# A change to a kernel

A Trainium2 kernel in raw Bass. Each change is traced through the code before it is run; then its result is given, and at the end why.

## The inputs

From the reference program:

~~~python
D_MODEL = 1024
BATCH = 1
SEQ = 256
DEPTH = 2
CHUNK = 64
Q_BLOCK = 128
NORM_EPS = 1e-6
N_MIXERS = 2
N_GDN_LAYERS = (DEPTH + 1) // 2
N_MLA_LAYERS = DEPTH // 2
GDN_K_HEADS = D_MODEL // 128
GDN_V_HEADS = 2 * GDN_K_HEADS
GDN_HEAD_K = 128
GDN_HEAD_V = 128
GDN_CONV = 4
GDN_KEY_DIM = GDN_K_HEADS * GDN_HEAD_K
GDN_VAL_DIM = GDN_V_HEADS * GDN_HEAD_V
GDN_CONV_DIM = 2 * GDN_KEY_DIM + GDN_VAL_DIM
GDN_IN_DIM = GDN_CONV_DIM + GDN_VAL_DIM + 2 * GDN_V_HEADS
MLA_HEADS = D_MODEL // 128
MLA_Q_RANK = 3 * D_MODEL // 8
MLA_KV_RANK = D_MODEL // 4
MLA_NOPE = 128
MLA_ROPE = 64
MLA_V = 128
MLA_IN_DIM = MLA_Q_RANK + MLA_KV_RANK + MLA_ROPE
ROPE_BASE = 10000.0
D_FF = -(-8 * D_MODEL // (3 * 256)) * 256
HEAD_DIM = 64
ROPE_THETA = 10000.0
BLOCK = 128
NEG_INF = -1e30
DA_HEADS = D_MODEL // (2 * HEAD_DIM)
DA_QK = DA_HEADS * 2 * HEAD_DIM
DA_V = DA_HEADS * 2 * HEAD_DIM
WINDOW = 128
SW_HEADS = D_MODEL // HEAD_DIM
SW_KV_HEADS = 4
SW_GROUP = SW_HEADS // SW_KV_HEADS
def setup_inputs(seed=0):
    out = dict(first_inputs(seed))
    for name, value in second_inputs(seed + 1).items():
        if name != "x":
            out[name + "_2"] = value
    return out
def setup_inputs(seed=0):
    import zlib
    import numpy as np
    out = dict(_drawn_inputs(seed))
    spreads = {}
    factors = {'gdn_out_norm': 2.866,
     'mla_q_norm': 8.0,
     'mla_kv_norm': 6.503,
     'ffn_norm_2': 3.323,
     'da_q_norm_2': 5.159,
     'da_k_norm_2': 5.117,
     'da_subln_2': 3.762,
     'kv_norm_2': 8.0,
     'k_norm_2': 8.0,
     'sw_q_norm_2': 8.0,
     'sw_sinks_2': 24.132}
    for name, (base, spread) in spreads.items():
        noise = np.random.default_rng([zlib.crc32(name.encode()), seed]).standard_normal(out[name].shape)
        drawn = base * np.exp(spread * noise) if base else spread * noise
        out[name] = __import__('jax').numpy.asarray(drawn.astype(out[name].dtype))
    for name, factor in factors.items():
        out[name] = (out[name] * factor).astype(out[name].dtype)
    return out
~~~

## The kernel

This version passes the check below. Parts that the changes do not touch are left out, as marked.

~~~python
from contextlib import ExitStack
import math
import concourse.bass as bass
from concourse import mybir
F32 = mybir.dt.float32
F32R = mybir.dt.float32r
I32 = mybir.dt.int32
ALU = mybir.AluOpType
ACT = mybir.ActivationFunctionType
AX_X = mybir.AxisListType.X
P = 128
SEQ = 256
T = SEQ // P
D = 1024
KC = D // P
DFF = 2816
FT = DFF // P
HALF = 512
CHUNK = 64
EPS = 1e-6
KH, VH, GD = 8, 16, 128
QKV = (2 * KH + VH) * GD
VAL = VH * GD
QKV_TILES = QKV // P
TAPS = 4
GH = 4
GROUPS = VH // GH
GA = GH // 2
LEVELS = 7
LH, NOPE, ROPE = 8, 128, 64
# ... lines 31 to 36 left out
SPLIT = 2
# ... lines 38 to 60 left out
class Signals:
    def __init__(self, sem):
        self.x_loaded = sem("x_loaded")
        self.ident_loaded = sem("ident_loaded")
        self.consts_loaded = sem("consts_loaded")
# ... lines 66 to 79 left out
        self.hi = sem("hi")
# ... lines 81 to 90 left out
        self.tp_psum = sem("tp_psum")
# ... lines 92 to 96 left out
        self.silu_done = sem("silu_done")
        self.ba_abs = sem("ba_abs")
        self.ba_act = sem("ba_act")
        self.gl_ready = sem("gl_ready")
        self.gcum_psum = sem("gcum_psum")
        self.gcum_ready = sem("gcum_ready")
        self.eg_ready = sem("eg_ready")
        self.squares_done = sem("squares_done")
# ... lines 105 to 111 stand in the diff
        self.kt_ready = sem("kt_ready")
        self.vt_ready = sem("vt_ready")
        self.khT_psum = sem("khT_psum")
# ... lines 115 to 138 left out
        self.g_end = sem("g_end")
        self.z_silu = sem("z_silu")
        self.oss_inv = sem("oss_inv")
        self.oss_ready = sem("oss_ready")
        self.og_ready = sem("og_ready")
# ... lines 144 to 163 left out
        self.first, self.nk, self.pieces = first, nk, nk // 2
class FeedForward:
    def __init__(self, f, gu, down):
        self.f, self.gu, self.down = f, gu, down
# ... lines 168 to 171 left out
class Rounds:
    def __init__(self, sem, name, rounds, unroll, scale, mask, dv, steps):
        self.rounds, self.unroll, self.scale, self.mask, self.dv = rounds, unroll, scale, mask, dv
# ... lines 175 to 182 left out
        self.end = sem(f"{name}_end")
class Chain:
    def __init__(self, eng, sem):
        self.eng, self.sem, self.n, self.turn = eng, sem, 0, 0
# ... lines 187 to 190 left out
    def wait(self):
        self.eng.wait_ge(self.sem, self.turn + self.n)
# ... lines 193 to 195 left out
    def end(self, times):
        assert self.n - self.start == self.per, (self.n - self.start, self.per)
        self.n = self.start + times * self.per
        self.turn = 0
def turns(eng, count, body):
    whole = count // RING
    with eng.Fori(0, whole) as i:
        for j in range(RING):
            body(j, i)
    for j in range(count - whole * RING):
        body(j, whole)
def program(nc, a, out):
    with ExitStack() as ctx:
        def sb(name, cols, dt=F32, rows=P):
            return ctx.enter_context(nc.sbuf_tensor(name, [rows, cols], dt))
        def sem(name):
            return ctx.enter_context(nc.semaphore(name))
# ... lines 213 to 219 left out
        with ExitStack() as under:
            arena = under.enter_context(nc.sbuf_tensor("arena", [P, 12288], F32))
        parts = sb("parts", 12288, F32R)
        work = sb("work", 11648)
# ... lines 224 to 233 left out
        gfin, lam_row, alog, dtb, sinks = (vector(n) for n in ("final_norm", "da_lambda_2", "gdn_a_log", "gdn_dt_bias", "sw_sinks_2"))
        def view(region, at, *shape):
            n = 1
            for d in shape:
                n *= d
            flat = region[:, at:at + n]
            names = "abcd"[:len(shape)]
            if len(shape) == 1:
                return flat
            return flat.rearrange(f"p ({' '.join(names)}) -> p {' '.join(names)}",
                                  **{c: d for c, d in zip(names[1:], shape[1:])})
# ... lines 245 to 247 left out
        ident, ones = const("ident"), const("ones")
# ... lines 249 to 260 left out
        pieces = []
        def add(items):
            first = len(pieces)
# ... lines 264 to 270 left out
        GU = FT // 2
        def add_projection(w, nk):
            return Projection(add([piece(w, 2 * k, 2, 0, D) for k in range(nk // 2)]), nk)
        def add_ffn(f, wgu, wd):
            first = add([piece(wgu, 0, KC, m * DFF + c * 256, 256) for c in range(GU) for m in range(2)])
# ... lines 276 to 279 left out
        a_qkv = add([piece(a["gdn_w_in"], 0, KC, c * 256, 256) for c in range(16)])
        a_z = add(halves(a["gdn_w_in"], [(QKV + c0, n) for c0, n in of_width(4, HALF)]))
        a_gout = add_projection(a["gdn_w_out"], VH)
        ffns = [add_ffn(0, a["ffn_w_gate_up"][0], a["ffn_w_down"][0])]
        a_lat = add(halves(a["mla_w_in"], [(0, HALF), (HALF, LAT - HALF)]))
        a_qup = add([piece(a["mla_w_q_up"], 0, QR // P, c * 384, 384) for c in range(4)])
        a_kvup = add([piece(a["mla_w_kv_up"], 0, KVR // P, c * 1024, 1024) for c in range(2)])
        a_lout = add_projection(a["mla_w_out"], LH)
        ffns.append(add_ffn(1, a["ffn_w_gate_up"][1], a["ffn_w_down"][1]))
        a_da = add(halves(a["da_w_qkv"], of_width(6, HALF)))
        a_dout = add_projection(a["da_w_o"], 8)
        ffns.append(add_ffn(2, a["w_gate_up_2"][0], a["w_down_2"][0]))
        a_kv = add(halves(a["w_kv"], of_width(1, HALF)))
        a_swq = add(halves(a["sw_w_q"], of_width(2, HALF)))
        a_sout = add_projection(a["sw_w_o"], 8)
        ffns.append(add_ffn(3, a["w_gate_up_2"][1], a["w_down_2"][1]))
        PROJECTIONS = [pr.first for pr in (a_gout, ffns[0].down, a_lout, ffns[1].down, a_dout, ffns[2].down, a_sout,
                                           ffns[3].down)]
        STATS = 9
        aT = view(parts, 0, 2, FT, SEQ)
        sg = view(work, 0, 2, HALF)
        qkvT = view(arena, 0, QKV_TILES, SEQ)
        squares = view(arena, 8192, 2 * KH, SEQ)
        gd_o = view(arena, 8192, T, VAL)
        gd_z = view(arena, 0, T, VAL)
        gd_oT = view(parts, 0, 2, VH, SEQ)
        cv = view(work, 0, 4, 2, SEQ)
        cw = convw[:, :].rearrange("p (k t) -> p k t", k=TAPS)
        w_at = [0]
        def take(*shape):
            n = 1
            for d in shape:
                n *= d
            v = view(work, w_at[0], *shape)
# ... lines 314 to 316 left out
        g_qs = take(GA, SEQ)
        g_kt = take(T, GA, GD)
        g_khT = take(GA, SEQ)
        g_vt = take(T, GH, GD)
        g_qk = take(T, GH, P)
        g_d = take(T, GH, P)
        g_at = take(T, GH, P)
        g_as = take(2, T, GH, P)
        under_as = w_at[0] - 2 * T * GH * P
        g_vn, g_vd, g_s, g_r = (view(work, under_as + n * GH * GD, GH, GD) for n in range(4))
        g_x = take(T, GH, P)
        g_y = take(T, GH, P)
        g_p = take(T, GH, P)
        g_ks = g_y.rearrange("p t h n -> p (t h n)")[:, 0:GA * SEQ].rearrange("p (q n) -> p q n", q=GA)
        g_vs = g_p.rearrange("p t h n -> p (t h n)").rearrange("p (h n) -> p h n", h=GH)
        g_gu = g_qk
        ba = cell(T * 2 * VH).rearrange("p (t n) -> p t n", t=T)
# ... lines 334 to 338 left out
        tmp32 = [cell(T * VH).rearrange("p (t n) -> p t n", t=T) for _ in range(3)]
        rqk = cell(T * 2 * KH).rearrange("p (t n) -> p t n", t=T)
        oss = cell(T * VH).rearrange("p (t n) -> p t n", t=T)
# ... lines 342 to 385 left out
        def heads_of(t):
            return gd_o[:, t, :].rearrange("p (h n) -> p h n", n=GD)
        FINAL = 4
# ... lines 389 to 404 left out
        def split_high(act, n, i=0):
            if n >= len(pieces):
                return
            act.wait_ge(w_ready[n % RING], i * 16 + 16 * (n // RING + 1))
            if n >= SPLIT:
                act.wait_ge(s.piece_used, i * RING + (n - SPLIT + 1))
            nc.scalar.activation(piece_slot(w_high, n), piece_slot(ring, n), ACT.Copy).then_inc(s.w_hi, 1)
        def split_low(dve, n, i=0):
            if n >= len(pieces):
                return
            dve.wait_ge(s.w_hi, i * RING + (n + 1))
            nc.vector.tensor_tensor(piece_slot(w_low, n), piece_slot(ring, n), piece_slot(w_high, n).bitcast(F32),
                                    ALU.subtract).then_inc(s.w_lo, 1)
# ... lines 418 to 420 left out
        def add_transposes(fills, banks):
            base = sum(len(c.fills) for c in calls)
            split = len(fills[0][1][0][0].shape) == 3
            call = Transposes(fills, banks, base, sum(len(c.fills) for c in calls if c.splits >= 0) if split else -1)
            calls.append(call)
            return call
        def emptied(eng, g):
            eng.wait_ge(s.tp_a if g % 2 else s.tp_v, g // 2 + 1)
        def transposed(eng, call):
            end = call.base + len(call.fills) - 1
# ... lines 431 to 438 stand in the diff
                for src, col in ins:
                    rows, cols = src.shape[0], src.shape[1]
                    last = nc.tensor.transpose(bank[0:cols, col:col + rows], src, ident[0:rows, 0:rows])
                last.then_inc(s.tp_psum, 1)
        def empty_banks(eng, call, odd):
            for n, (_, outs) in enumerate(call.fills):
                g = call.base + n
                bank = B[call.banks[n % len(call.banks)]]
                if call.splits >= 0:
                    if odd:
                        eng.wait_ge(s.tp_psum, g + 1)
                        for dst, col, n_cols, by in outs:
                            last = nc.scalar.activation(dst[:, 0, :], bank[:, col:col + n_cols], ACT.Copy,
                                                        scale=1.0 if by is None else by)
                        last.then_inc(s.hi, 1)
                    else:
                        eng.wait_ge(s.hi, call.splits + n + 1)
# ... lines 456 to 491 left out
        tp_gd = add_transposes(pair_fills(lambda t, f: gd_o[:, t, f * P:(f + 1) * P], gd_oT, VH, gain("gdn_out_norm", 0)), [0, 1, 2, 3])
# ... lines 493 to 510 left out
        def ds(start, size):
            return bass.ds(start, size)
# ... lines 513 to 524 left out
        def _(pe):
            mm = nc.tensor.matmul
            def norm(k):
                m = TURN[k]
                for t in range(T):
                    pe.wait_ge(s.hn_a, 2 * m + t + 1)
                    if t:
                        pe.wait_ge(s.hn_v, m + 1)
                    for n, (ins, _) in enumerate(tp_norm[k].fills):
                        for src, col in ins[t::T]:
                            last = nc.tensor.transpose(B[n][:, col:col + P], src, ident)
                        if t:
                            last.then_inc(s.tp_psum, 1)
                transposed(pe, tp_norm[k])
# ... lines 539 to 575 left out
            def ffn(F):
# ... lines 577 to 582 left out
                projection(F.down, aT, lambda n: pe.wait_ge(s.ffn_act, F.f * GU + n + 3))
            def attention(A, q, k, v):
                def round_(u, g):
# ... lines 586 to 598 left out
                    pe.wait_ge(A.end, i + 1)
# ... lines 600 to 607 left out
                with pe.Fori(0, A.rounds // A.unroll) as g:
# ... lines 609 to 612 left out
            nc.tensor.transpose(B[0][:, 0:N_GAINS], work[0:N_GAINS, 0:P], ident[0:N_GAINS, 0:N_GAINS]).then_inc(s.table_psum, 1)
            nc.tensor.transpose(B[1][:, 0:P], work[:, P:2 * P], ident).then_inc(s.table_psum, 1)
            pe.wait_ge(s.table_ready, 2)
            norm(0)
            w = landed(pe, a_ba)
            for t in range(T):
                for k in range(KC):
                    last = mm3(B[4][:, t * 2 * VH:(t + 1) * 2 * VH], [hT[:, b, k, t * P:(t + 1) * P] for b in range(2)],
                               [w[b][:, k, :] for b in range(2)], k == 0, k == KC - 1)
            last.then_inc(s.piece_used, 1)
            def qkv(j, i):
                pe.wait_ge(s.conv_done, i * RING + (j + 1))
                tile_pair(B[j], a_qkv, j, i)
            turns(pe, 16, qkv)
            pe.wait_ge(s.consts_loaded, 16)
# ... lines 628 to 644 stand in the diff
                pe.wait_ge(s.gu_ready, g + 1)
                for t in range(T):
                    last = mm(B[3 + t][:, :], ones, g_gu[:, t, :, :].rearrange("p h n -> p (h n)"), start=True, stop=True)
                last.then_inc(s.gb_psum, 1)
                pe.wait_ge(s.kt_ready, g + 1)
                for t in range(T):
                    for q in range(GA):
# ... lines 652 to 657 stand in the diff
                        kT = g_khT[:, q, t * P:(t + 1) * P]
                        mm(B[6][:, at], kT, kT, start=True, stop=True)
                        last = mm(B[7][:, at], kT, g_qs[:, q, t * P:(t + 1) * P], start=True, stop=True)
                last.then_inc(s.kk_psum, 1)
                pe.wait_ge(s.y0_ready, g + 1)
                for t in range(T):
                    for h in range(GH):
# ... lines 665 to 667 left out
                for lv in range(1, LEVELS):
                    pe.wait_ge(s.as_ready, g * (LEVELS - 1) + lv)
                    for t in range(T):
                        if lv > 1:
                            pe.wait_ge(s.xy_ready, g * (2 * LEVELS - 2) + (2 * (lv - 2) + t + 1))
                        for h in range(GH):
                            last = mm(B[2 + t][:, h * P:(h + 1) * P], g_as[:, lv % 2, t, h, :], g_x[:, t, h, :], start=True, stop=True)
                        last.then_inc(s.p_psum, 1)
                    for t in range(T):
                        pe.wait_ge(s.p_ready, g * (2 * LEVELS - 2) + (2 * (lv - 1) + t + 1))
                        for h in range(GH):
# ... lines 679 to 685 left out
                def heads(bank, lhs, rhs, done):
                    for h in range(GH):
# ... lines 688 to 695 left out
                heads(4, lambda h: g_qs[:, h // 2, P:2 * P], lambda h: g_s[:, h, :], s.qs_psum)
                pe.wait_ge(s.r_ready, g + 1)
                heads(5, lambda h: g_y[:, 1, h, :], lambda h: g_r[:, h, :], s.u_psum)
                pe.wait_ge(s.vn1_ready, g + 1)
                heads(6, lambda h: g_qk[:, 1, h, :], lambda h: g_vn[:, h, :], s.o_psum)
            pe.wait_ge(s.g_end, GROUPS + 1)
# ... lines 702 to 709 stand in the diff
            ffn(ffns[0])
            norm(2)
            by_tokens(a_lat, HALF, lambda t: B[t])
            by_tokens(a_lat + 2, LAT - HALF, lambda t: B[2 + t])
# ... lines 714 to 761 left out
            pe.wait_ge(lat_rounds.end, LH // 2 + 1)
# ... lines 763 to 782 left out
            norm(6)
            ffn(ffns[2])
            norm(7)
            by_tokens(a_kv, HALF, lambda t: B[t], src=hT2)
            for c in range(2):
                by_tokens(a_swq + 2 * c, HALF, lambda t: B[2 + 2 * c + t])
            pe.wait_ge(s.sw_roped, 1)
            fill_banks(pe, tp_sq)
            transposed(pe, tp_sq)
            attention(sw_rounds,
                      lambda j, t: (at_q[64 * j:64 * j + 64, 0, t * P:(t + 1) * P],),
                      lambda j, t, g, u: (at_k[64 * j:64 * j + 64, 0:(t + 1) * P],),
                      lambda j, kt, g, u: w_v[:, kt, ds(g * HD, HD)])
            pe.wait_ge(sw_rounds.end, SW_HEADS // 2 + 1)
            fill_banks(pe, tp_so)
            transposed(pe, tp_so)
            projection(a_sout, at_oT)
            norm(8)
            ffn(ffns[3])
        @block.scalar
# ... lines 803 to 809 stand in the diff
                        act.wait_ge(s.x_ready, 2 * k + t - 1)
                    else:
                        act.wait_ge(s.x_loaded, 16)
                    f(hn[:, t, :], x[:, t, :], ACT.Square, accum_out=ssq[:, t:t + 1]).then_inc(s.sq_done, 1)
                    act.wait_ge(s.inv_done, 2 * k + t + 1)
                    f(rstd[:, t:t + 1], inv[:, t:t + 1], ACT.Sqrt).then_inc(s.rstd_done, 1)
                    if k == FINAL:
                        continue
# ... lines 818 to 823 stand in the diff
                def gate(j, i):
                    used(act, F.gu + j, i)
                    split_high(act, F.gu + j + SPLIT, i)
                    if j % 2 == 0:
                        pair = i * 2 + j // 2
                        act.wait_ge(s.ffn_act, pair + (F.f * GU + 1))
                        f(sg[:, j // 2, :], B[j][:, :], ACT.Silu).then_inc(s.ffn_sg, 1)
# ... lines 831 to 837 stand in the diff
                    for u in range(A.unroll):
                        i = g * A.unroll + u
                        act.wait_ge(A.max, i + 2)
                        for j in range(2):
                            if sink:
                                for t in range(T):
                                    n = 2 * j + t
                                    f(esink[:, n:n + 1], sink(i * 2 + j), ACT.Exp, bias=nmax[:, n:n + 1])
                            for t in range(T):
                                n = 2 * j + t
                                at = at_s[:, j, t * P:t * P + (t + 1) * P]
                                last = f(at, at, ACT.Exp, bias=nmax[:, n:n + 1], accum_out=esum[:, n:n + 1])
                            last.then_inc(A.exps, 1)
                        for j in range(2):
                            act.wait_ge(A.pT_psum, i * 2 + (j + 1))
                            f(at_pT[:, j, :], B[4 + j][:, 0:3 * P], ACT.Copy).then_inc(A.pT, 1)
            act.dma_start(consts[:, 0:P], a["consts"][:, 0:P]).then_inc(s.ident_loaded, 16)
            act.dma_start(work[0:N_GAINS, 0:P], a["gain_rows"]).then_inc(s.rows_loaded, 16)
            act.dma_start(work[:, P:2 * P], a["gdn_conv_w"].rearrange("k (t n) -> (k t) n", n=P)).then_inc(s.rows_loaded, 16)
            for n in range(SPLIT):
                split_high(act, n)
            act.dma_start(consts[:, P:N_CONST], a["consts"][:, P:N_CONST]).then_inc(s.consts_loaded, 16)
# ... lines 860 to 863 left out
            for n in range(4):
                f(seed[:, n:n + 1], seed[:, 8 + n:9 + n], ACT.Copy).then_inc(s.silu_done, 1)
            act.wait_ge(s.table_ready, 2)
            norm(0)
            act.wait_ge(s.angles, 1)
            for n, src in enumerate((turn_, ang)):
                for b in range(2):
# ... lines 871 to 876 stand in the diff
                act.wait_ge(s.conv_done, i * RING + (j + 5))
# ... lines 878 to 899 stand in the diff
                last.then_inc(s.vt_ready, 1)
                act.wait_ge(s.diff_ready, g + 1)
                f(g_d.rearrange("p t h n -> p (t h n)"), g_d.rearrange("p t h n -> p (t h n)"), ACT.Exp).then_inc(s.dexp_ready, 1)
                act.wait_ge(s.x0_psum, g + 1)
                for t in range(T):
                    last = f(g_x[:, t, :, :].rearrange("p h n -> p (h n)"), B[t][:, :], ACT.Copy)
                last.then_inc(s.x0_ready, 1)
                for lv in range(1, LEVELS):
                    for t in range(T):
                        act.wait_ge(s.p_psum, g * (2 * LEVELS - 2) + (2 * (lv - 1) + t + 1))
                        f(g_p[:, t, :, :].rearrange("p h n -> p (h n)"), B[2 + t][:, :], ACT.Copy).then_inc(s.p_ready, 1)
                act.wait_ge(s.s_psum, g + 1)
                f(g_s.rearrange("p h n -> p (h n)"), B[2][:, :], ACT.Copy).then_inc(s.s_ready, 1)
            act.wait_ge(s.g_end, GROUPS + 1)
            for n in range(8):
                used(act, a_z + n)
                split_high(act, a_z + n + SPLIT)
                if n % 2 == 0:
# ... lines 918 to 930 stand in the diff
                if n % 2 == 0:
                    continue
                at, cols = (0, HALF) if n == 1 else (HALF, LAT - HALF)
                for t in range(T):
                    own(f(l_cat[:, t, at:at + cols], B[n - 1 + t][:, 0:cols], ACT.Copy))
            own.wait()
            for t in range(T):
                own(f(scratch[:, 0:QR], l_cat[:, t, 0:QR], ACT.Square, accum_out=lss[:, t:t + 1]))
                own.wait()
                last = f(scratch[:, 0:KVR], l_cat[:, t, QR:QR + KVR], ACT.Square, accum_out=lss[:, T + t:T + t + 1])
# ... lines 941 to 945 left out
            f(lss, lss, ACT.Sqrt).then_inc(s.lss_ready, 1)
            act.wait_ge(s.latT_psum, 1)
            f(l_krT, B[5][:, SEQ:2 * SEQ], ACT.Copy)
            for dst, bank, at, by in latents():
                last = f(dst[:, 0, :], B[bank][:, at:at + SEQ], ACT.Copy, scale=by)
            last.then_inc(s.lat_hi, 1)
            for c in range(4):
                used(act, a_qup + c)
                split_high(act, a_qup + c + SPLIT)
                f(l_qnT[:, 2 * c:2 * c + 2, :].rearrange("p h n -> p (h n)"), B[c][:, :], ACT.Copy)
                for t in range(T):
                    at = (2 * (c // 2) + t) * P
                    last = f(l_qraw[:, t, 2 * c:2 * c + 2, :].rearrange("p h n -> p (h n)"), B[4 + c % 2][:, at:at + P], ACT.Copy)
                last.then_inc(s.qup_copied, 1)
            for c in range(2):
                used(act, a_kvup + c)
                split_high(act, a_kvup + c + SPLIT)
                for n in range(2):
                    m = 2 * c + n
                    f(l_knT[:, 2 * m:2 * m + 2, :].rearrange("p h n -> p (h n)"), B[[6, 7, 0, 1][m]][:, :], ACT.Copy).then_inc(s.kn_ready, 1)
            empty_banks(act, tp_qr, 1)
# ... lines 967 to 975 stand in the diff
                split_high(act, a_da + n + SPLIT)
                if n % 2:
                    for t in range(T):
                        f(d_qkv[:, t, (n // 2) * HALF:(n // 2 + 1) * HALF], B[(n - 1 + t) % 8][:, :], ACT.Copy).then_inc(s.da_copied, 1)
            act.wait_ge(s.hss_inv, 1)
            f(hss, hss, ACT.Sqrt).then_inc(s.hss_ready, 1)
            act.wait_ge(s.da_roped, 1)
            f(lam[:, 0:2], lam[:, 0:2], ACT.Exp).then_inc(s.lam_ready, 1)
            empty_banks(act, tp_dq, 1)
            attention(da_rounds)
            act.wait_ge(s.hss_inv, 2)
# ... lines 987 to 995 stand in the diff
                if n % 2 == 0:
                    continue
                for t in range(T):
                    if n == 1:
                        f(w_k[:, t, :, :].rearrange("p h n -> p (h n)"), B[t][:, 0:256], ACT.Copy)
                        f(w_v[:, t, :], B[t][:, 256:512], ACT.Copy).then_inc(s.sw_copied, 1)
                    else:
                        f(w_q[:, t, (n // 2 - 1) * HALF:(n // 2) * HALF], B[n - 1 + t][:, :], ACT.Copy).then_inc(s.sw_copied, 1)
            act.wait_ge(s.hss_inv, 3)
            f(hss[:, 0:40], hss[:, 0:40], ACT.Sqrt).then_inc(s.hss_ready, 1)
            empty_banks(act, tp_sq, 1)
# ... lines 1007 to 1013 stand in the diff
            v = nc.vector
            own = Chain(dve, s.dve_step)
            ts, tt, stt = v.tensor_scalar, v.tensor_tensor, v.scalar_tensor_tensor
            def norm(k, pr=None):
                for t in range(T):
                    if pr:
                        if t == 0:
                            dve.wait_ge(s.sums, PROJECTIONS.index(pr.first) + 1)
                        else:
                            used(dve, pr.first + pr.pieces - 1)
                        for h in range(2):
# ... lines 1025 to 1030 stand in the diff
                    own(ts(inv[:, t:t + 1], ssq[:, t:t + 1], 1.0 / D, EPS, ALU.mult, ALU.add))
                    own.wait()
                    v.reciprocal(inv[:, t:t + 1], inv[:, t:t + 1]).then_inc(s.inv_done, 1)
                if k == STATS:
                    return
                if k == FINAL:
                    for t in range(T):
                        dve.wait_ge(s.rstd_done, 2 * k + t + 1)
                        stt(x[:, t, :], x[:, t, :], rstd[:, t:t + 1], gfin, ALU.mult, ALU.mult).then_inc(s.x_ready, 1)
                    dve.wait_ge(s.x_ready, 2 * FINAL + 2)
                    split_low(dve, pr.first + pr.pieces - 1 + SPLIT)
                    return
                dve.wait_ge(s.rstd_done, 2 * k + 2)
                ts(hn[:, 1, HALF:D], x[:, 1, HALF:D], rstd[:, 1:2], None, ALU.mult).then_inc(s.hn_v, 1)
                if pr:
# ... lines 1046 to 1052 stand in the diff
                    used(dve, F.gu + j, i)
                    split_low(dve, F.gu + j + SPLIT, i)
                    if j % 2:
# ... lines 1056 to 1058 left out
                        tt(at, at, B[j][:, :], ALU.mult).then_inc(s.ffn_prod, 1)
                turns(dve, 2 * GU, product)
                projection(F.down)
            def attention(A, write, sink=None):
                with dve.Fori(0, A.rounds // A.unroll) as g:
                    for u in range(A.unroll):
# ... lines 1065 to 1068 left out
                        for j in range(2):
                            dve.wait_ge(A.scores, i * 2 + (j + 1))
                            own(stt(at_s[:, j, :], B[j][:, 0:3 * P], A.scale, A.mask, ALU.mult, ALU.add))
# ... lines 1072 to 1079 left out
                        ts(nmax, nmax, -1.0, None, ALU.mult).then_inc(A.max, 1)
# ... lines 1081 to 1090 left out
            def lengths(parts, d):
                at = 0
                for src, n in parts:
                    for t in range(T):
                        sq = scratch[:, 0:n * d].rearrange("p (g n) -> p g n", n=d)
# ... lines 1096 to 1102 left out
                v.reciprocal(hss[:, 0:at], hss[:, 0:at]).then_inc(s.hss_inv, 1)
# ... lines 1104 to 1138 left out
            v.memset(seed[:, 26:27], 0.0).then_inc(s.g_end, 1)
            for n, A in enumerate((lat_rounds, da_rounds, sw_rounds)):
                v.memset(seed[:, 4 + n:5 + n], 0.0).then_inc(A.max, 1)
                v.memset(seed[:, 27 + n:28 + n], 0.0).then_inc(A.end, 1)
            for n in range(SPLIT):
                split_low(dve, n)
# ... lines 1145 to 1148 left out
            ts(sub, sub, 1.0 - LAMBDA_INIT, None, ALU.mult).then_inc(s.table_ready, 1)
# ... lines 1150 to 1152 left out
            norm(0)
            def conv(j, i):
                if j == 0:
                    own.begin(i, 7 * RING)
# ... lines 1157 to 1168 stand in the diff
                                   c[:, q, lag:SEQ], ALU.mult, ALU.add)
                        if lag < TAPS - 1 or q == 0:
                            own(last)
# ... lines 1172 to 1179 stand in the diff
            own.wait()
            own(tt(tmp32[0], ba[:, :, VH:2 * VH], dtb.unsqueeze(1).to_broadcast([P, T, VH]), ALU.add))
            own.wait()
            stt(tmp32[1], tmp32[0], -1.0, tmp32[0], ALU.mult, ALU.max).then_inc(s.ba_abs, 1)
            dve.wait_ge(s.ba_act, 1)
            own(stt(tmp32[0], tmp32[0], 0.0, tmp32[1], ALU.max, ALU.add))
            own(ts(beta, tmp32[2], 1.0, None, ALU.add))
# ... lines 1187 to 1192 stand in the diff
            tt(ed0, B[5][:, T * VH:T * VH + VH], gcum[:, 0, :], ALU.subtract).then_inc(s.gcum_ready, 1)
            dve.wait_ge(s.eg_ready, 1)
            own(ts(neg_eg1, eg1, -1.0, None, ALU.mult))
            dve.wait_ge(s.ssq_psum, 1)
            own(ts(rqk.rearrange("p t n -> p (t n)"), B[6][:, 0:T * 2 * KH], 1e-6, None, ALU.add))
            own.wait()
            v.reciprocal(rqk, rqk).then_inc(s.rqk_inv, 1)
            dve.wait_ge(s.rqk_sqrt, 1)
            own(ts(rqk[:, :, 0:KH], rqk[:, :, 0:KH], GD ** -0.5, None, ALU.mult))
            own.wait()
            with dve.Fori(0, GROUPS) as g:
# ... lines 1204 to 1209 stand in the diff
                        n = t * GA + q
                        last = ts(g_kt[:, t, q, :], B[0][:, n * P:(n + 1) * P], rqk[:, t, ds(g * GA + (KH + q), 1)], None, ALU.mult)
                last.then_inc(s.kt_ready, 1)
                dve.wait_ge(s.gb_psum, g + 1)
                for t in range(T):
                    for h in range(GH):
                        last = ts(g_d[:, t, h, :], B[3 + t][:, h * P:(h + 1) * P], of_head(gcum[:, t, :], h), 0.0,
# ... lines 1217 to 1222 left out
                for t in range(T):
                    for h in range(GH):
                        n = t * GA + h // 2
# ... lines 1226 to 1238 left out
                stt(y8, y8, -1.0, ident.unsqueeze(1).to_broadcast([P, T * GH, P]), ALU.mult, ALU.add).then_inc(s.y0_ready, 1)
                dve.wait_ge(s.y0_ready, g + 1)
                dve.wait_ge(s.x0_ready, g + 1)
                for lv in range(1, LEVELS):
                    for t in range(T):
# ... lines 1244 to 1248 left out
                        tt(yt, yt, B[6 + t][:, :], ALU.subtract).then_inc(s.xy_ready, 1)
# ... lines 1250 to 1261 left out
                for h in range(GH):
                    last = stt(g_r[:, h, :], in_bank(3)(h), of_head(neg_eg1, h), g_vt[:, 1, h, :], ALU.mult, ALU.add)
                last.then_inc(s.r_ready, 1)
                dve.wait_ge(s.o_psum, g * 2 + 1)
                for h in range(GH):
                    ts(gd_o[:, 0, ds(g * (GH * P) + h * P, P)], in_bank(1)(h), rqk[:, 0, ds(g * GA + h // 2, 1)], None, ALU.mult)
# ... lines 1268 to 1272 left out
                own(tt(g_r.rearrange("p h n -> p (h n)"), B[6][:, :], g_vd.rearrange("p h n -> p (h n)"), ALU.add))
                own.wait()
                for h in range(GH):
                    last = ts(gd_o[:, 1, ds(g * (GH * P) + h * P, P)], g_r[:, h, :], rqk[:, 1, ds(g * GA + h // 2, 1)], None, ALU.mult)
# ... lines 1277 to 1300 stand in the diff
            ffn(ffns[0])
            norm(2, ffns[0].down)
            for n in range(4):
                split_low(dve, a_lat + n + SPLIT)
            dve.wait_ge(s.lss_done, 1)
            own(ts(lss[:, 0:T], lss[:, 0:T], 1.0 / QR, EPS, ALU.mult, ALU.add))
            own(ts(lss[:, T:2 * T], lss[:, T:2 * T], 1.0 / KVR, EPS, ALU.mult, ALU.add))
            own.wait()
            v.reciprocal(lss, lss).then_inc(s.lss_inv, 1)
# ... lines 1310 to 1316 left out
            for t in range(T):
                own(ts(l_cat[:, t, 0:QR], l_cat[:, t, 0:QR], lss[:, t:t + 1], None, ALU.mult))
                last = ts(l_cat[:, t, QR:QR + KVR], l_cat[:, t, QR:QR + KVR], lss[:, T + t:T + t + 1], None, ALU.mult)
# ... lines 1320 to 1332 left out
            for c in range(2):
                used(dve, a_kvup + c)
                split_low(dve, a_kvup + c + SPLIT)
                for t in range(T):
                    v.tensor_copy(l_v[:, t, c * HALF:(c + 1) * HALF], B[2 + 2 * t + c][:, :]).then_inc(s.v_ready, 1)
            empty_banks(dve, tp_qr, 0)
            def lat_write(g, u, i):
# ... lines 1340 to 1344 left out
                last.then_inc(lat_rounds.end, 1)
# ... lines 1346 to 1374 left out
            def da_write(g, u, i):
# ... lines 1376 to 1382 left out
                last.then_inc(da_rounds.end, 1)
            attention(da_rounds, da_write)
            dve.wait_ge(da_rounds.end, DA_HEADS + 1)
# ... lines 1386 to 1412 left out
            def sw_write(g, u, i):
# ... lines 1414 to 1418 left out
                last.then_inc(sw_rounds.end, 1)
# ... lines 1420 to 1426 left out
        def _(pool):
            gp = nc.gpsimd
            own = Chain(pool, s.pool_step)
            ts, tt, copy = gp.tensor_scalar, gp.tensor_tensor, gp.tensor_copy
            pool.wait_ge(s.consts_loaded, 16)
# ... lines 1432 to 1434 left out
            for n in range(4):
                own(ts(ang[:, n, :], const("inv_freq"), posf[:, n:n + 1], None, ALU.mult))
            own.wait()
            own(ts(turn_, ang, 1.0 / (2 * math.pi), ROUND, ALU.mult, ALU.add))
            own.wait()
            own(ts(turn_, turn_, -ROUND, None, ALU.add))
            own.wait()
            for part in TWO_PI:
                own(ts(m1, turn_, -part, None, ALU.mult))
                own.wait()
                own(tt(ang, ang, m1, ALU.add))
                own.wait()
            own(ts(turn_, ang, math.pi / 2, None, ALU.add))
            own.wait()
            own(ts(m1, turn_, 1.0 / (2 * math.pi), ROUND, ALU.mult, ALU.add))
            own.wait()
            own(ts(m1, m1, -ROUND, -2 * math.pi, ALU.add, ALU.mult))
            own.wait()
            own(tt(turn_, turn_, m1, ALU.add))
# ... lines 1454 to 1471 stand in the diff
                pool.wait_ge(s.at_ready, g + 1)
                for lv in range(1, LEVELS):
                    if lv > 2:
                        pool.wait_ge(s.p_psum, g * (2 * LEVELS - 2) + 2 * (lv - 2))
                    tt(g_as[:, lv % 2, :, :, :].rearrange("p t h n -> p (t h) n"), g_at.rearrange("p t h n -> p (t h) n"),
                       level_mask(lv), ALU.mult).then_inc(s.as_ready, 1)
            def hidden(F, pair, turn):
                pool.wait_ge(s.ffn_prod, pair + (F.f * GU + 1))
                high, low = (aT[:, b, ds(pair * 2, 2), :].rearrange("p q n -> p (q n)") for b in range(2))
                copy(high, sg[:, turn, :]).then_inc(s.ffn_hi, 1)
                pool.wait_ge(s.ffn_hi, pair + (F.f * GU + 1))
                tt(low, sg[:, turn, :], high.bitcast(F32), ALU.subtract).then_inc(s.ffn_act, 1)
            def ffn(F):
                with pool.Fori(0, GU // 2) as i:
# ... lines 1486 to 1488 left out
            def stage(A, copies):
                with pool.Fori(0, A.rounds // A.unroll) as g:
# ... lines 1491 to 1517 left out
        at, cols = CONST[name]
# ... lines 1519 to 1556 left out
~~~

## The check

Each version is built for the chip and then run in the instruction-level simulator with its race detector on. The run must end, and the outputs must be finite and agree with the reference within bounds. A version can fail by a data race, a semaphore race, a deadlock, NaN or inf, wrong values, a read of memory that it has not written, or a refusal by the build. The simulator fills memory that was never written with NaN and refuses most reads of bytes that still belong to an earlier tile.

## Change 1, to the kernel above

~~~diff
--- before.py
+++ after.py
@@ -105,7 +105,9 @@
         self.ssq_psum = sem("ssq_psum")
         self.rqk_inv = sem("rqk_inv")
         self.rqk_sqrt = sem("rqk_sqrt")
-        self.g_staged = sem("g_staged")
+        self.ks_staged = sem("ks_staged")
+        self.vs_staged = sem("vs_staged")
+        self.qs_staged = sem("qs_staged")
         self.gu_ready = sem("gu_ready")
         self.gb_psum = sem("gb_psum")
         self.kv_psum = sem("kv_psum")
@@ -431,8 +433,10 @@
             emptied(eng, end)
             if end:
                 emptied(eng, end - 1)
-        def fill_banks(pe, call):
+        def fill_banks(pe, call, ready=None):
             for n, (ins, _) in enumerate(call.fills):
+                if ready:
+                    ready(n)
                 bank = B[call.banks[n % len(call.banks)]]
                 if n >= len(call.banks):
                     emptied(pe, call.base + n - len(call.banks))
@@ -628,17 +632,19 @@
             pe.wait_ge(s.gl_ready, 1)
             mm(B[5][:, 0:T * VH], const("cum"), gl.rearrange("p t n -> p (t n)"), start=True, stop=True)
             mm(B[5][:, T * VH:T * VH + VH], ones, gl[:, 0, :], start=True, stop=True).then_inc(s.gcum_psum, 1)
-            pe.wait_ge(s.squares_done, 1)
+            pe.wait_ge(s.squares_done, KH)
             for t in range(T):
                 for h in range(2 * KH):
                     n = t * 2 * KH + h
                     last = mm(B[6][:, n:n + 1], squares[:, h, t * P:(t + 1) * P], ones[:, 0:1], start=True, stop=True)
             last.then_inc(s.ssq_psum, 1)
             with pe.Fori(0, GROUPS) as g:
-                pe.wait_ge(s.g_staged, g + 1)
+                pe.wait_ge(s.ks_staged, g + 1)
                 for t in range(T):
                     for q in range(GA):
                         nc.tensor.transpose(B[0][:, (t * GA + q) * P:(t * GA + q + 1) * P], g_ks[:, q, t * P:(t + 1) * P], ident)
+                pe.wait_ge(s.vs_staged, g + 1)
+                for t in range(T):
                     for h in range(GH):
                         last = nc.tensor.transpose(B[1 + t][:, h * P:(h + 1) * P], g_vs[:, h, t * P:(t + 1) * P], ident)
                 last.then_inc(s.kv_psum, 1)
@@ -652,6 +658,7 @@
                         last = nc.tensor.transpose(B[5][:, q * SEQ + t * P:q * SEQ + (t + 1) * P], g_kt[:, t, q, :], ident)
                 last.then_inc(s.khT_psum, 1)
                 pe.wait_ge(s.khT_ready, g + 1)
+                pe.wait_ge(s.qs_staged, g + 1)
                 for t in range(T):
                     for q in range(GA):
                         at = slice((t * GA + q) * P, (t * GA + q + 1) * P)
@@ -702,8 +709,7 @@
             for c in range(4):
                 by_tokens(a_z + 2 * c, HALF, lambda t: B[4 + (2 * c + t) % 4],
                           lambda t: c >= 2 and pe.wait_ge(s.z_silu, 2 * c + t - 3))
-            pe.wait_ge(s.og_ready, 1)
-            fill_banks(pe, tp_gd)
+            fill_banks(pe, tp_gd, lambda n: pe.wait_ge(s.og_ready, n // 2 + 1))
             transposed(pe, tp_gd)
             projection(a_gout, gd_oT)
             norm(1)
@@ -803,7 +809,7 @@
         def _(act):
             f = nc.scalar.activation
             own = Chain(act, s.act_step)
-            def norm(k):
+            def norm(k, pr=None):
                 f(warm[:, k:k + 1], seed[:, 8:9], ACT.Sqrt)
                 for t in range(T):
                     if k:
@@ -818,6 +824,8 @@
                     act.wait_ge(s.rstd_done, 2 * k + t + 1)
                     cols = D if t == 0 else HALF
                     f(hn[:, t, 0:cols], x[:, t, 0:cols], ACT.Copy, scale=rstd[:, t:t + 1]).then_inc(s.hn_a, 1)
+                if pr:
+                    split_high(act, pr.first + pr.pieces - 1 + SPLIT)
                 if k != FINAL:
                     empty_banks(act, tp_norm[k], 1)
             def ffn(F):
@@ -831,7 +839,7 @@
                 turns(act, 2 * GU, gate)
                 projection(F.down)
             def projection(pr):
-                for n in range(pr.pieces):
+                for n in range(pr.pieces - 1):
                     split_high(act, pr.first + n + SPLIT)
             def attention(A, sink=None):
                 with act.Fori(0, A.rounds // A.unroll) as g:
@@ -871,6 +879,13 @@
                     last = f(rope[:, b, n, :, :], src[:, 2 * b:2 * b + 2, :], ACT.Sin)
             last.then_inc(s.rope_ready, 1)
             split_high(act, a_ba + SPLIT)
+            act.wait_ge(s.consts_loaded, 16)
+            act.wait_ge(s.ba_abs, 1)
+            own(f(tmp32[1], tmp32[1], ACT.Exp, scale=-1.0))
+            f(tmp32[2], ba[:, :, 0:VH], ACT.Exp, scale=-1.0)
+            f(alog, alog, ACT.Exp)
+            own.wait()
+            f(tmp32[1], tmp32[1], ACT.Ln, bias=ones[:, 0:1]).then_inc(s.ba_act, 1)
             def silu(j, i):
                 used(act, a_qkv + j, i)
                 split_high(act, a_qkv + j + SPLIT, i)
@@ -878,22 +893,15 @@
                 f(qkvT[:, ds(i * (2 * RING) + 2 * j, 2), :].rearrange("p q n -> p (q n)"),
                   cv[:, j, :, :].rearrange("p q n -> p (q n)"), ACT.Silu).then_inc(s.silu_done, 1)
             turns(act, 16, silu)
-            act.wait_ge(s.silu_done, 4 + 16)
-            f(squares.rearrange("p h n -> p (h n)"), qkvT[:, 0:2 * KH, :].rearrange("p h n -> p (h n)"),
-              ACT.Square).then_inc(s.squares_done, 1)
-            act.wait_ge(s.consts_loaded, 16)
-            act.wait_ge(s.ba_abs, 1)
-            own(f(tmp32[1], tmp32[1], ACT.Exp, scale=-1.0))
-            f(tmp32[2], ba[:, :, 0:VH], ACT.Exp, scale=-1.0)
-            f(alog, alog, ACT.Exp)
-            own.wait()
-            f(tmp32[1], tmp32[1], ACT.Ln, bias=ones[:, 0:1]).then_inc(s.ba_act, 1)
             act.wait_ge(s.gcum_ready, 1)
             f(ed0, ed0, ACT.Exp)
             f(eg1, gcum[:, 1, :], ACT.Exp).then_inc(s.eg_ready, 1)
             act.wait_ge(s.rqk_inv, 1)
             f(rqk, rqk, ACT.Sqrt).then_inc(s.rqk_sqrt, 1)
             with act.Fori(0, GROUPS) as g:
+                act.wait_ge(s.g_end, g + 1)
+                f(g_vs.rearrange("p q n -> p (q n)"), qkvT[:, ds(g * GH + 2 * KH, GH), :].rearrange("p q n -> p (q n)"),
+                  ACT.Copy).then_inc(s.vs_staged, 1)
                 act.wait_ge(s.kv_psum, g + 1)
                 for t in range(T):
                     last = f(g_vt[:, t, :, :].rearrange("p h n -> p (h n)"), B[1 + t][:, :], ACT.Copy)
@@ -918,13 +926,14 @@
                     continue
                 for t in range(T):
                     f(gd_z[:, t, (n // 2) * HALF:(n // 2 + 1) * HALF], B[4 + (n - 1 + t) % 4][:, :], ACT.Silu).then_inc(s.z_silu, 1)
-            act.wait_ge(s.oss_inv, 1)
-            f(oss, oss, ACT.Sqrt).then_inc(s.oss_ready, 1)
+                if n == 5:
+                    act.wait_ge(s.oss_inv, 1)
+                    f(oss, oss, ACT.Sqrt).then_inc(s.oss_ready, 1)
             empty_banks(act, tp_gd, 1)
             projection(a_gout)
-            norm(1)
+            norm(1, a_gout)
             ffn(ffns[0])
-            norm(2)
+            norm(2, ffns[0].down)
             for n in range(4):
                 used(act, a_lat + n)
                 split_high(act, a_lat + n + SPLIT)
@@ -967,9 +976,9 @@
             attention(lat_rounds)
             empty_banks(act, tp_lo, 1)
             projection(a_lout)
-            norm(3)
+            norm(3, a_lout)
             ffn(ffns[1])
-            norm(FINAL)
+            norm(FINAL, ffns[1].down)
             norm(5)
             for n in range(12):
                 used(act, a_da + n)
@@ -987,9 +996,9 @@
             f(hss[:, 0:T * 8], hss[:, 0:T * 8], ACT.Sqrt).then_inc(s.hss_ready, 1)
             empty_banks(act, tp_do, 1)
             projection(a_dout)
-            norm(6)
+            norm(6, a_dout)
             ffn(ffns[2])
-            norm(7)
+            norm(7, ffns[2].down)
             for n in range(6):
                 used(act, a_kv + n)
                 split_high(act, a_kv + n + SPLIT)
@@ -1007,7 +1016,7 @@
             attention(sw_rounds, lambda h: sinks[:, ds(h, 1)])
             empty_banks(act, tp_so, 1)
             projection(a_sout)
-            norm(8)
+            norm(8, a_sout)
             ffn(ffns[3])
         @block.vector
         def _(dve):
@@ -1025,6 +1034,8 @@
                             at = x[:, t, h * HALF:(h + 1) * HALF]
                             last = tt(at, B[4 + 2 * t + h][:, :], at, ALU.add)
                         last.then_inc(s.x_ready, 1)
+                        if t == 0:
+                            split_low(dve, pr.first + pr.pieces - 2 + SPLIT)
                     if k == STATS:
                         continue
                     dve.wait_ge(s.sq_done, 2 * k + t + 1)
@@ -1046,7 +1057,7 @@
                     split_low(dve, pr.first + pr.pieces - 1 + SPLIT)
                 empty_banks(dve, tp_norm[k], 0)
             def projection(pr):
-                for n in range(pr.pieces - 1):
+                for n in range(pr.pieces - 2):
                     split_low(dve, pr.first + n + SPLIT)
             def ffn(F):
                 def product(j, i):
@@ -1157,12 +1168,13 @@
                 bank = B[j][:, :].rearrange("p (q n) -> p q n", q=2)
                 c = cv[:, j, :, :]
                 used(dve, a_qkv + j, i)
-                split_low(dve, a_qkv + j + SPLIT, i)
                 dve.wait_ge(s.silu_done, i * RING + (j + 1))
                 at = i * (2 * RING) + 2 * j
                 for q in range(2):
                     own(ts(c[:, q, :], bank[:, q, :], cw[:, TAPS - 1, ds(at + q, 1)], None, ALU.mult))
                 for lag in range(1, TAPS):
+                    if lag == 2:
+                        split_low(dve, a_qkv + j + SPLIT, i)
                     own.wait()
                     for q in range(2):
                         last = stt(c[:, q, lag:SEQ], bank[:, q, 0:SEQ - lag], cw[:, TAPS - 1 - lag, ds(at + q, 1)],
@@ -1172,8 +1184,6 @@
                 last.then_inc(s.conv_done, 1)
             used(dve, a_ba)
             split_low(dve, a_ba + SPLIT)
-            turns(dve, 16, conv)
-            own.end(4)
             dve.wait_ge(s.small_loaded, 16 * N_SMALL)
             dve.wait_ge(s.consts_loaded, 16)
             own(v.tensor_copy(ba.rearrange("p t n -> p (t n)"), B[4][:, 0:T * 2 * VH]))
@@ -1187,6 +1197,8 @@
             own.wait()
             own(v.reciprocal(beta, beta))
             stt(gl, tmp32[0], -1.0, alog.unsqueeze(1).to_broadcast([P, T, VH]), ALU.mult, ALU.mult).then_inc(s.gl_ready, 1)
+            turns(dve, 16, conv)
+            own.end(4)
             dve.wait_ge(s.gcum_psum, 1)
             own(v.tensor_copy(gcum.rearrange("p t n -> p (t n)"), B[5][:, 0:T * VH]))
             own.wait()
@@ -1204,6 +1216,9 @@
                 def of_head(vec, h):
                     return vec[:, ds(g * GH + h, 1)]
                 own.begin(g, G_STEPS)
+                dve.wait_ge(s.g_end, g + 1)
+                v.tensor_copy(g_ks.rearrange("p q n -> p (q n)"),
+                              qkvT[:, ds(g * GA + KH, GA), :].rearrange("p q n -> p (q n)")).then_inc(s.ks_staged, 1)
                 dve.wait_ge(s.kv_psum, g + 1)
                 for t in range(T):
                     for q in range(GA):
@@ -1277,24 +1292,28 @@
                 last.then_inc(s.g_end, 1)
             own.end(GROUPS)
             dve.wait_ge(s.g_end, GROUPS + 1)
+            sq = [work[:, t * VAL:(t + 1) * VAL].rearrange("p (h n) -> p h n", n=GD) for t in range(T)]
             for n in range(8):
                 split_low(dve, a_z + n + SPLIT)
-            for t in range(T):
-                sq = work[:, t * VAL:(t + 1) * VAL].rearrange("p (h n) -> p h n", n=GD)
-                own(tt(sq, heads_of(t), heads_of(t), ALU.mult))
-                own.wait()
-                own(v.reduce_sum(oss[:, t, :], sq, AX_X))
-            own.wait()
-            own(ts(oss, oss, 1.0 / GD, EPS, ALU.mult, ALU.add))
-            own.wait()
-            v.reciprocal(oss, oss).then_inc(s.oss_inv, 1)
-            dve.wait_ge(s.oss_ready, 1)
-            for t in range(T):
-                own(tt(heads_of(t), heads_of(t), oss[:, t, :].unsqueeze(2).to_broadcast([P, VH, GD]), ALU.mult))
-            own.wait()
-            dve.wait_ge(s.z_silu, 8)
-            flat = gd_o.rearrange("p t n -> p (t n)")
-            tt(flat, flat, gd_z.rearrange("p t n -> p (t n)"), ALU.mult).then_inc(s.og_ready, 1)
+                if n < T:
+                    own(tt(sq[n], heads_of(n), heads_of(n), ALU.mult))
+                elif n < 2 * T:
+                    own.wait()
+                    own(v.reduce_sum(oss[:, n - T, :], sq[n - T], AX_X))
+                elif n == 4:
+                    own.wait()
+                    own(ts(oss, oss, 1.0 / GD, EPS, ALU.mult, ALU.add))
+                    own.wait()
+                    v.reciprocal(oss, oss).then_inc(s.oss_inv, 1)
+                elif n > 5:
+                    dve.wait_ge(s.oss_ready, 1)
+                    t = n - 6
+                    own(tt(heads_of(t), heads_of(t), oss[:, t, :].unsqueeze(2).to_broadcast([P, VH, GD]), ALU.mult))
+            own.wait()
+            for c in range(4):
+                dve.wait_ge(s.z_silu, 2 * c + 2)
+                at = slice(c * HALF, (c + 1) * HALF)
+                tt(gd_o[:, :, at], gd_o[:, :, at], gd_z[:, :, at], ALU.mult).then_inc(s.og_ready, 1)
             empty_banks(dve, tp_gd, 0)
             projection(a_gout)
             norm(1, a_gout)
@@ -1454,18 +1473,20 @@
             own.wait()
             own(ts(turn_, turn_, PI_IN, -PI_IN, ALU.min, ALU.max))
             ts(ang, ang, PI_IN, -PI_IN, ALU.min, ALU.max).then_inc(s.angles, 1)
+            with pool.Fori(0, KH) as i:
+                pool.wait_ge(s.silu_done, i + 5)
+                heads2 = qkvT[:, ds(i * 2, 2), :]
+                tt(squares[:, ds(i * 2, 2), :], heads2, heads2, ALU.mult).then_inc(s.squares_done, 1)
             pool.wait_ge(s.silu_done, 4 + 16)
             pool.wait_ge(s.gl_ready, 1)
             with pool.Fori(0, GROUPS) as g:
                 own.begin(g, LEVELS - 1)
                 pool.wait_ge(s.g_end, g + 1)
-                copy(g_ks.rearrange("p q n -> p (q n)"), qkvT[:, ds(g * GA + KH, GA), :].rearrange("p q n -> p (q n)"))
-                copy(g_qs.rearrange("p q n -> p (q n)"), qkvT[:, ds(g * GA, GA), :].rearrange("p q n -> p (q n)"))
-                copy(g_vs.rearrange("p q n -> p (q n)"), qkvT[:, ds(g * GH + 2 * KH, GH), :].rearrange("p q n -> p (q n)")).then_inc(s.g_staged, 1)
                 for t in range(T):
                     last = tt(g_gu[:, t, :, :], const("cum").unsqueeze(1).to_broadcast([P, GH, P]),
                               gl[:, t, ds(g * GH, GH)].unsqueeze(2).to_broadcast([P, GH, P]), ALU.mult)
                 last.then_inc(s.gu_ready, 1)
+                copy(g_qs.rearrange("p q n -> p (q n)"), qkvT[:, ds(g * GA, GA), :].rearrange("p q n -> p (q n)")).then_inc(s.qs_staged, 1)
                 pool.wait_ge(s.dexp_ready, g + 1)
                 d8 = g_d.rearrange("p t h n -> p (t h) n")
                 tt(d8, d8, const("incl").unsqueeze(1).to_broadcast([P, T * GH, P]), ALU.mult).then_inc(s.d_ready, 1)
~~~

### Trace

1. Hunks in order.
- Signals: `g_staged` becomes `ks_staged`, `vs_staged`, `qs_staged`.
- `fill_banks` gains a `ready(n)` callback.
- PE: `squares_done` is awaited at KH = 8, the staging wait is split in three, and `og_ready` is awaited per fill.
- ACT: `norm(k, pr)` takes over the last `split_high` of a projection. The beta/decay activations move ahead of the silu loop. Squares leave, and the `g_vs` copy and the early `oss` sqrt arrive.
- DVE: one more `split_low` moves into `norm`. `split_low` moves to lag 2 in `conv`, and the ba block moves before `conv`. The `g_ks` copy arrives, and the output norm is interleaved with the a_z splits.
- Pool: squares in eight trips; `g_qs` is copied after `g_gu`.

2. Squares. Does pool read tiles before silu writes them? Four seeds raise `silu_done` to 4, and silu n writes tiles 2n and 2n+1. Trip i waits `i + 5`, so silu i is finished: trip 0 waits 5 for tiles 0,1; trip 4 waits 9 for tiles 8,9; trip 7 waits 12 for tiles 14,15. Eight increments meet PE's wait at 8. `squares` is arena 8192..12287, past the end of `qkvT` at 8192. The region is now written while PE still reads hT. However, `gd_o` fills the same columns while a_z reads its source, so the printed plan does not put that source there. Both operands are SBUF, which is legal for GpSimd.

3. The removed ACT wait `act.wait_ge(s.silu_done, 4 + 16)`. ACT now reads V tiles, written by its own silu, in the `g_vs` copy. The Trainium skill's VectorE page warns that same-engine read-after-write needs a semaphore, citing a ScalarE case too. Is there a chain?
For g = 0 the tiles are 16..19, from silu 8 and 9. Conv 15 waits `silu_done` 16, which covers silu 0..11. DVE then raises `gcum_ready`, which ACT awaits before the loop.
For g = 1 the tiles are 20..23, silu 10 and 11, covered likewise.
For g = 2 the tiles are 24..27, silu 12 and 13. Here `g_end` 3 follows DVE's use of `gb_psum`, which follows `gu_ready` from pool after its `silu_done` 20 wait. g = 3 uses the same chain, so every trip is ordered.

4. `g_ks` by DVE reads tiles 8..15. DVE waited `ssq_psum`, which follows eight squares, hence silu 0..7. `g_ks` aliases `g_y` and `g_vs` aliases `g_p`; both writers wait `g_end` g+1, the wait pool formerly held. PE reads them after `ks_staged` and `vs_staged`, and DVE's later writes of `g_y` follow `kv_psum`. ACT's later writes of `g_p` follow `p_psum`.

5. Does `cv` (work 0..2047) still protect silu reads from `g_kt` (512..1023)? DVE writes `g_kt` after `kv_psum`, which follows `vs_staged`, an ACT increment behind silu 15. The PSUM page calls the ScalarE queue strict FIFO. `g_qs` (0..511) is written after pool's `silu_done` 20.
Banks 0..3 held conv inputs. Silu 15 waits conv_done 20, ACT's `rqk_sqrt` follows, and DVE awaits that before `ks_staged`; PE's transposes into B[0..2] are behind it.

6. `g_qs`: kk is the first printed PE reader and now waits `qs_staged` g+1. Pool's rewrite waits `g_end`, after `heads(4, ...)`. Pool awaits nothing between `gu_ready` and the copy, so there is no cycle.

7. Ba block. DVE: `used(dve, a_ba)`, split, loads, B[4] copy, `ba_abs`, then waits `ba_act`. ACT waits `ba_abs` before silu 0 and has no conv dependency there. ACT exponentiates `alog` after `ba_abs`, behind DVE's `small_loaded` wait. The FIFO increment on Ln publishes all three activations. No deadlock.
The cell placement is left out, so an alias with angle scratch cannot be tested.
The conv chain: 2 + 2 + 2 + 1 = 7 own steps, matching `7 * RING`, and the later `end(4)` covers 16 calls; the ba steps just raise the base count.

8. `split_low` at lag 2. Conv n waits `w_hi` from silu n's `split_high`, which ACT issues before waiting for conv n. PE's piece for call n+1 was split by conv n−1. That closes.

9. Projection tails. With SPLIT = 2, ACT issues n = 0..pieces−2 in `projection` and the last in `norm`. DVE issues 0..pieces−3, then pieces−2 after t = 0's `x_ready`, then pieces−1 after `hn_v`.
PE's last piece needs the split issued at n = pieces−3, which is already done. The t = 0 split waits a `w_hi` that ACT raised in `projection`. The final `split_low` waits an ACT `split_high` that comes after rstd work only.
FINAL: ACT's `continue` leaves the loop body and still reaches `if pr`; DVE splits after `x_ready`.
All seven ACT norms after a projection are given `pr`; after ffns[3] the missing index is past `len(pieces)` and would return. Piece order is kept.

10. Output norm. DVE n = 0,1 square; n = 2,3 reduce after `own.wait()`; n = 4 scales, waits, and raises `oss_inv`. ACT at n = 5 does `split_high(a_z + 7)` first, then waits `oss_inv`. DVE n = 5 needs only that split. DVE n = 6 needs ACT's n = 6 split, after the sqrt, which needs DVE n = 4 only. PE's c = 3 waits `z_silu` 3 and 4, given at ACT n = 3. No cycle.
`own.wait()` precedes the gated multiplies; chunk c waits `z_silu` 2c+2, both token tiles.

11. Could `n // 2 + 1` overshoot four increments? Norm's fills put T = 2 tiles of two features in a 512-column bank, and `pair_fills` over 16 heads gives eight fills on that pattern. Its body is unprinted. Fill 7 then waits 4; fills 2c and 2c+1 hold heads 4c..4c+3, exactly chunk c.
Fill 4 waits an emptied bank from DVE, which is after all four chunks and waits nothing of those fills. `og_ready` 4 implies `z_silu` 8 before projection reuses banks 4..7.

12. Weighing: no fault is found on the printed lines. The riskiest new access is ACT's `g_vs` read of its own silu results without a direct wait; conv 15's wait through `act.wait_ge(s.gcum_ready, 1)` closes the first trip. Unseen cell aliasing stays as residue. The forecast is a pass.

Verdict before the run: it passes the check (chance of passing: 84 in 100).

### Result

The version failed with a data race.

~~~text
RaceCondition: Single-core race (core 0)
WRITE(parts) without proper synchronization with prior op READ(arena) which is DVE instruction #525, but this WRITE is only synchronized with DVE instructions through #524.
Prior Instruction I-7650 : DVE TensorTensor wait:S[z_silu]>=4 out=[dt.float32@arena_set+8704:[[12288, 128], [2048, 2], [1, 512]]] in=[dt.float32@arena_set+8704:[[12288, 128], [2048, 2], [1, 512]], dt.float32@arena_set+512:[[12288, 128], [2048, 2], [1, 512]]] op=AluOpType.mult  update:S[og_ready]++1
Current Instruction I-5832 : ACT Activation wait:S[tp_psum]>=6 out=[dt.float32r@parts_set+512:[[12288, 128], [1, 512]]] in=[dt.float32@bank1_set:[[512, 128], [1, 512]], 0, dt.float32@gains_set+77:[[79, 128], [1, 1]], 0] func=ActivationFunctionType.Copy  update:S[hi]++1
~~~

## Trying a fix

The message pits ACT's write of `parts` +512, at `tp_psum` 6, against DVE's read of `arena` +512, the `og_ready` multiply that waits `z_silu` 4. The `under` stack closes before `parts` is allocated, so the two share bytes. `gd_z` fills columns 0..4095, and so does the high half of `gd_oT`. Fill n copies its high part to 512n..512n+511: for n = 0..3 that is token tile 0 of chunk n, afterwards token tile 1 of chunk n-4. The new callback waits `n // 2 + 1`, which counts source heads only, so fill 1 follows chunk 0 while chunk 1 still reads its destination. Fills 2 and 3 slip likewise. A repair must order fill n behind chunk min(n, 3) as long as `gd_z` and `gd_oT` share bytes; PE's existing wait carries this to ACT through `tp_psum`, without another semaphore.

~~~diff
--- before.py
+++ after.py
@@ -710,5 +710,5 @@
                 by_tokens(a_z + 2 * c, HALF, lambda t: B[4 + (2 * c + t) % 4],
                           lambda t: c >= 2 and pe.wait_ge(s.z_silu, 2 * c + t - 3))
-            fill_banks(pe, tp_gd, lambda n: pe.wait_ge(s.og_ready, n // 2 + 1))
+            fill_banks(pe, tp_gd, lambda n: pe.wait_ge(s.og_ready, min(n + 1, 4)))
             transposed(pe, tp_gd)
             projection(a_gout, gd_oT)
~~~

Fills 0..3 now wait 1, 2, 3 and 4, so the high copy lands only after its `gd_z` chunk has been read in both token tiles. Fills 4..7 wait 4, which also covers their sources. DVE raises all four increments before emptying any bank of this call, so no cycle arises. The low half at 4096..8191 misses `gd_z`. The remaining risk is a fault in the later projection and norm tails that the race hid; their counts close on the printed lines. Chance of passing: 87 in 100.

The patched version passed the check.

The run confirms that holding fills 1 to 3 back clears the race; the patched version was not run on a chip. It cures the fault and keeps the four chunks, but holds back those transposes, though only ACT's copies clash. The body of `pair_fills` is left out, so each fill's destination is inferred from its arguments; the message shows it only for fill 1. A wait inside the copies would also do. "A repair must order fill n behind chunk min(n, 3)" is too strong: fills 4 and 5 need chunk 2, and fill 4's `emptied` wait already covers the rest.

## Why change 1 failed

The rule is that a copy has to be ordered after the last reads of what it overwrites, as well as after the writes of what it reads. It applies here because the two `view` lines start at column 0 of buffers that share memory. Before the change one multiply read all of `gd_z` ahead of the only `og_ready`, so every fill followed it.

A chip can be harmed: the Trainium skill's architecture page says engines run independently and unsynchronised access to the same memory is a real hazard.

The trace in hindsight. Step 11 went wrong. It tested `lambda n: pe.wait_ge(s.og_ready, n // 2 + 1)` only as a guard on what the transposes read, and rightly found that fills 2c and 2c+1 hold the heads of chunk c. It never asked where ACT's copies of those fills land, or what the later chunks still had to read.

Three printed facts show the loss: `arena` lives inside the `under` block that ends before `parts`, `gd_z` starts at arena column 0, and `gd_oT` starts at parts column 0. Writing out one early fill's destination against the same columns of `gd_z` was enough.

Step 11's note that fill 4 waits for a bank emptied by DVE after all chunks is sound, but leaves fills 1 to 3 open; the patched version closes those three. Step 12 named the `g_vs` read as the riskiest access and forecast a pass; the access that failed was ACT's copy into `gd_oT`.

To carry over. When one completion signal is split into per-chunk signals, check the consumer's writes as well as its reads: the columns that each write overwrites, followed through allocations that reuse freed memory, must have no unordered reader left in the later chunks.
